# A change to a kernel

A Trainium2 kernel in Tile. Each change is traced through the code before it is run; then its result is given, and at the end why.

## The inputs

From the reference program:

~~~python
D_MODEL = 1024
BATCH = 1
SEQ = 256
DEPTH = 1
HEAD_DIM = 64
N_ATTN_HEADS = (D_MODEL // 2) // HEAD_DIM
ATTN_WIDTH = N_ATTN_HEADS * HEAD_DIM
MOBA_BLOCK = 256
MOBA_TOPK = 3
Q_CHUNK = 128
SGU_WIDTH = D_MODEL // 2
N_SGU_GROUPS = 8
SGU_GROUP_DIM = SGU_WIDTH // N_SGU_GROUPS
SGU_CHUNK = 128
D_FF = 4 * D_MODEL
N_MOD = 6
IN_WIDTH = 3 * ATTN_WIDTH + 2 * SGU_WIDTH + 2 * D_MODEL
EPS = 1e-6
_first_inputs = first_inputs
_narrow_inputs = first_inputs
DEPTH_2 = 2
GRID_W = 64
CTX_LEN = 256
MLA_HEADS = 8
Q_LORA = 256
KV_LORA = 128
QK_NOPE = 64
QK_ROPE = 32
V_HEAD = 64
QK_HEAD = QK_NOPE + QK_ROPE
ROPE_BASE = 10000.0
Q_BLOCK = 128
FNET_GROUPS = 4
FNET_GROUP_DIM = 64
FNET_C = FNET_GROUPS * FNET_GROUP_DIM
CONV_C = 256
CONV_W = 31
N_BRANCH = 3
PEER_HEADS = 8
N_KEYS = 128
N_EXPERTS = N_KEYS * N_KEYS
D_KEY = 128
PEER_TOPK = 16
PEER_CHUNK = 128
KV_IN = KV_LORA + QK_ROPE
REST_SPLITS = [Q_LORA, Q_LORA + FNET_C, Q_LORA + FNET_C + 2 * CONV_C]
def setup_inputs(seed=0):
    out = dict(first_inputs(seed))
    for name, value in second_inputs(seed + 1).items():
        if name != "x":
            out[name + "_2"] = value
    return out
def setup_inputs(seed=0):
    import zlib
    import numpy as np
    out = dict(_drawn_inputs(seed))
    spreads = {}
    factors = {'ctx_2': 8.0,
     'c_ctx_2': 8.0,
     'b_mod_2': 8.0,
     'g_norm1_2': 8.0,
     'g_ckv_2': 8.0,
     'w_ukv_2': 4.322,
     'g_cq_2': 8.0,
     'w_uq_2': 8.0,
     'g_qn_2': 8.0,
     'g_kn_2': 8.0,
     'b_dw_2': 8.0,
     'g_cln_2': 8.0,
     'b_cln_2': 8.0,
     'wb_attn_2': 4.219,
     'g_norm2_2': 8.0,
     'w_query_2': 3.843,
     'sub_keys_2': 3.848,
     'u_tab_2': 4.317,
     'v_tab_2': 3.868}
    for name, (base, spread) in spreads.items():
        noise = np.random.default_rng([zlib.crc32(name.encode()), seed]).standard_normal(out[name].shape)
        drawn = base * np.exp(spread * noise) if base else spread * noise
        out[name] = jnp.asarray(drawn.astype(out[name].dtype))
    for name, factor in factors.items():
        out[name] = (out[name] * factor).astype(out[name].dtype)
    return out
~~~

## The kernel

This version passes the check below. Parts that the changes do not touch are left out, as marked.

~~~python
import copy
from contextlib import contextmanager
import numpy as np
import concourse.bass as bass
import concourse.tile as tile
from concourse import mybir
F32 = mybir.dt.float32
FR = mybir.dt.float32r
BF = mybir.dt.bfloat16
I32 = mybir.dt.int32
U32 = mybir.dt.uint32
AF = mybir.ActivationFunctionType
OP = mybir.AluOpType
AX = mybir.AxisListType
PSUM = bass.MemoryType.PSUM
D = 1024
T = 256
EPS = 1e-6
NEG = -1.0e30
NPICK = 128
NCAND = 112
GATHER = (0,)
# ... lines 23 to 28 stand in the diff
DENSE = ((2, (2, 2, 1)), (2, (2, 2, 2)))
def _cols(v):
    v = np.asarray(v).reshape(-1, 128)
    return v.T
def _chunks(w, nk, cw):
    K, N = w.shape
    a = w.reshape(K // (128 * nk), nk, 128, N // cw, cw).transpose(3, 0, 2, 1, 4)
    return np.ascontiguousarray(a.reshape(N // cw, K // (128 * nk), 128, nk * cw))
def _dft():
    s = np.arange(256)
    ang = 2.0 * np.pi * ((s[:, None] * s[None, :]) % 256) / 256.0
    ct = np.cos(ang) / 16.0
    st = -np.sin(ang) / 16.0
    d = np.arange(64)
    a2 = 2.0 * np.pi * ((d[:, None] * d[None, :]) % 64) / 64.0
    bd = np.zeros((128, 256))
    for b in range(2):
        bd[b * 64:b * 64 + 64, b * 64:b * 64 + 64] = np.cos(a2) / 8.0
# ... lines 47 to 60 left out
def _consts():
# ... lines 62 to 64 left out
    mask = np.concatenate([m, np.zeros((128, 128)), m], 1)
    iota = np.broadcast_to(p[None, :], (128, 128))
    return np.ascontiguousarray(
        np.concatenate([ident, mask, iota, _dft(), _rope()], 1).astype(np.float32))
# ... lines 69 to 71 left out
def _layout(inp):
# ... lines 73 to 87 left out
    add("b_ada", _cols(f["b_ada"][0]))
# ... lines 89 to 93 left out
    for l in range(2):
        s = str(l)
        add("b_mod" + s, _cols(f["b_mod_2"][l]))
# ... lines 97 to 130 left out
        a["wb_fc" + s] = np.ascontiguousarray(np.concatenate(
            [_chunks(f["wb_fnet_2"][l], 2, 256), _chunks(f["wb_conv_2"][l], 2, 256)], 3))
        a["w_out" + s] = _chunks(f["w_out_2"][l], 4, 256)
        a["w_query" + s] = _chunks(f["w_query_2"][l], 4, 256)
        sk = f["sub_keys_2"][l]
        k = np.zeros((128, 8, 256), np.float32)
        for p in range(2):
            k[p * 64:p * 64 + 64, :, p * 128:p * 128 + 128] = sk[:, p].transpose(2, 0, 1)
        a["keys" + s] = np.ascontiguousarray(k.reshape(128, 2, 1024).transpose(1, 0, 2))
        u = f["u_tab_2"][l]
        if l in GATHER:
            a["u" + s] = u
        a["uT" + s] = np.ascontiguousarray(
            u.reshape(128, 128, 8, 128).transpose(0, 3, 2, 1).reshape(128, 128, 1024))
        a["v" + s] = f["v_tab_2"][l]
    return a
class Net:
    def __init__(self, nc, tc, A, wp, cst, pp):
# ... lines 149 to 155 stand in the diff
        self.rank, self.credit = 0, 0.0
        self.low, self.turn, self.ahead, self.hbufs = "V", 0, 0, 1
    def view(self, side):
        v = copy.copy(self)
        v.side = side
        return v
    def ranked(self, steps):
        if not self.rank:
            return next(steps, "end")
        with self.tc.high_priority(offset=self.rank):
            return next(steps, "end")
    def advance(self):
        got = self.ranked(self.steps)
        if isinstance(got, str):
            self.past.add(got)
        return got
    def between(self, work, side, word):
        while word not in side.past:
            got = side.advance()
            self.credit += SHARE[len(side.past) % 2][got is None]
            while self.credit >= 1.0:
                self.credit -= 1.0
                if self.ranked(work) == "end":
                    return
    def until(self, word):
        while word not in self.past:
            self.advance()
    def alongside(self, lead, side, rate):
        credit = 0.0
        while True:
# ... lines 186 to 190 left out
            credit += rate[min(len(side.past), len(rate) - 1)]
            while credit >= 1.0:
                credit -= 1.0
                side.advance()
    def alone(self, lead):
        while self.ranked(lead) != "end":
            pass
# ... lines 198 to 203 left out
    def tile(self, shape, dt=F32, tag=None, bufs=1):
        return self.sb.tile(shape, dt, name=tag, tag=tag, bufs=bufs)
    @contextmanager
    def scope(self, name):
        old = self.sb
        with self.tc.tile_pool(name=name, bufs=1, side=self.side, reuse_waits="tile") as p:
# ... lines 210 to 213 left out
    def psum(self, name):
        with self.tc.tile_pool(name=name, bufs=1, space=PSUM, reuse_waits="tile") as p:
            yield p
    def ps(self, shape=(128, 512), role="ps"):
        p, tag, n = self.roles.get(role, self.roles["ps"])
        return p.tile(list(shape), F32, name=tag, tag=tag, bufs=n)
# ... lines 220 to 224 left out
    def setup(self):
        nc, A = self.nc, self.A
        self.cols = self.cp.tile([128, A["cols"].shape[1]], F32, name="cols")
        self.cst = self.cp.tile([128, C_N], F32, name="cst")
        nrow = A["rows"].shape[0]
        self.rows = self.cp.tile([128, nrow], F32, name="rows")
        self.xT = self.cp.tile([128, 8, T], F32, name="xT")
        self.cT = self.cp.tile([128, 8, T], F32, name="cT")
# ... lines 233 to 240 left out
        for n in (1024, 256):
            t = self.cp.tile([128, 128], F32, name=f"ones{n}")
# ... lines 243 to 245 left out
        self.iota16b = self.cp.tile([128, 16, 16], BF, name="iota16b")
        nc.vector.tensor_copy(self.iota16b, self.bc(io[:, :16], 1, [128, 16, 16]))
        self.eye32 = self.cp.tile([128, 32, 32], BF, name="eye32")
# ... lines 249 to 251 left out
    def bc(ap, axis, shape):
        v = ap.rearrange("p (o a) -> p o a", o=1) if axis == 1 else ap.rearrange("p (a o) -> p a o", o=1)
        return v.to_broadcast(shape)
    def wload(self, ap, n=1024):
        t = self.wp.tile([128, 1024], F32, name="w", tag="w", bufs=3)
        self.nc.sync.dma_start(t[:, :n], ap)
        return t
    def wload_a(self, ap, n):
        if not self.ahead:
            return self.wload(ap, n)
        t = self.tile([128, 768], F32, tag="wa", bufs=2)
        self.nc.sync.dma_start(t[:, :n], ap)
        return t
    def wsplit(self, ap, n=1024, lo_eng=None):
        nc = self.nc
        w = self.wload(ap, n)
        hi = self.wp.tile([128, 1024], FR, name="wh", tag="wh", bufs=3)
        lo = self.wp.tile([128, 1024], FR, name="wl", tag="wl", bufs=3)
# ... lines 270 to 275 stand in the diff
        mm = self.nc.tensor.matmul
        mm(out, a[0], b[0], start=start, stop=False, skip_group_check=True)
        mm(out, a[0], b[1], start=False, stop=False, skip_group_check=True)
        mm(out, a[1], b[0], start=False, stop=stop, skip_group_check=True)
    def mm_feat(self, ps, ap, src, k0, nk, first, last, off=0, n=1024):
        hl = ap if isinstance(ap, tuple) else self.wsplit(ap, n)
        hv, lv = [z[:, off:off + nk * 256].rearrange("p (k c) -> p k c", k=nk) for z in hl]
        for j in range(2):
            s = slice(j * 128, j * 128 + 128)
            for k in range(nk):
                self.mm3(ps[:, j * 256:j * 256 + 256], (hv[:, k, s], lv[:, k, s]),
                         (src[0][:, k0 + k, :], src[1][:, k0 + k, :]), first and j == 0 and k == 0,
                         last and j == 1 and k == nk - 1)
    def proj_feat(self, w, src, nk):
        ps = self.ps()
        nb = w.shape[0]
        for b in range(nb):
            self.mm_feat(ps, w[b], src, b * nk, nk, b == 0, b == nb - 1)
            yield self.step
        return ps
    def proj_tok(self, w, hT):
        ps = self.ps()
        for b in range(2):
            hi, lo = self.wsplit(w[b])
            hv, lv = [z.rearrange("p (k c) -> p k c", k=4) for z in (hi, lo)]
            for tt in range(2):
                s = slice(tt * 128, tt * 128 + 128)
                for k in range(4):
                    self.mm3(ps[:, tt * 256:tt * 256 + 256], (hT[0][:, 4 * b + k, s], hT[1][:, 4 * b + k, s]),
                             (hv[:, k, :], lv[:, k, :]), b == 0 and tt == 0 and k == 0, b == 1 and tt == 1 and k == 3)
            yield self.step
        return ps
    def mods_start(self, name, cname, M):
        nc = self.nc
        ca = self.ca[cname] = self.cp.tile([128, 8, 32], F32, name="ca" + name)
        nc.vector.memset(ca, 0.0)
# ... lines 312 to 320 stand in the diff
                for i in range(2):
                    j = 2 * h + i
                    mul = nc.tensor.matmul(ps[32 * j:32 * j + 32, :], ca[:, k, :], t[h][:, i * 512:i * 512 + 512],
                                           start=(k == 0), stop=(k == 7), skip_group_check=True,
                                           tile_position=(0, 32 * j))
# ... lines 326 to 345 stand in the diff
        t = self.cp.tile([128, 8], F32, name="gs" + g)
        self.nc.vector.scalar_tensor_tensor(t, scale, 1.0, self.col(g, 0, 8), op0=OP.add, op1=OP.mult)
        return t
    def rsqrt(self, r, v, t):
        nc = self.nc
        nc.scalar.activation(t, v, AF.Sqrt)
        nc.vector.reciprocal(r, t)
        nc.vector.tensor_tensor(t, r, r, op=OP.mult)
        nc.vector.scalar_tensor_tensor(t, t, -0.5, v, op0=OP.mult, op1=OP.mult)
        nc.vector.scalar_tensor_tensor(r, t, 1.5, r, op0=OP.add, op1=OP.mult)
    def rstd_b(self, x, nk, n):
        nc = self.nc
        ps = self.ps((128, T))
        for i in range(nk // 2):
            sq = self.mt().rearrange("p (a b) -> p a b", a=2)
            nc.scalar.activation(sq, x[:, 2 * i:2 * i + 2, :], AF.Square)
            for j in range(2):
# ... lines 363 to 368 left out
    def split_tile(self, tag, nk, bufs=1):
        return (self.tile([128, nk, T], FR, tag=tag + "h", bufs=bufs),
                self.tile([128, nk, T], FR, tag=tag + "l", bufs=bufs))
    def norm_mod(self, x, gs, sh, out=None):
# ... lines 373 to 375 left out
        for k in range(8):
            t = self.tile([128, T], F32, tag="nt", bufs=self.dbl)
            nc.vector.scalar_tensor_tensor(t, x[:, k, :], gs[:, k:k + 1], r, op0=OP.mult, op1=OP.mult)
            nc.scalar.activation(hi[:, k, :], t, AF.Identity, bias=sh[:, k:k + 1])
# ... lines 380 to 382 left out
    def split_from(self, hi, lo, src):
        self.nc.scalar.activation(hi, src, AF.Copy)
        self.nc.vector.tensor_tensor(lo, src, hi.bitcast(F32), op=OP.subtract)
    def resid(self, x, ps, f, gate, xin=None):
# ... lines 387 to 395 left out
    def transpose_into(self, ps, src):
        n = src.shape[0]
        self.nc.tensor.transpose(ps, src, self.ident[:n, :n])
# ... lines 399 to 406 left out
    def block1_mix(self, x):
        nc, A = self.nc, self.A
        shift, scale = yield from self.mod("a", 0, 0)
        hT = self.norm_mod(x, self.gs(scale, "g_mix"), shift)
        W = A["w_in"]
        m32 = x
        v = self.tile([128, 2, 512], F32, tag="v1")
        uv = self.tile([128, 8, T], F32, tag="uvqk")
        u, vs = uv[:, 0:4, :], uv[:, 4:8, :].rearrange("p (t a) b -> p t (a b)", t=2)
        for c in range(2):
            ps = yield from self.proj_tok(W[8 + c], hT)
            nc.scalar.activation(vs[:, :, c * 256:c * 256 + 256], ps.rearrange("p (a b) -> p a b", a=2),
                                 AF.Gelu_apprx_tanh)
        for c in range(2):
            self.act_pair(u, c, (yield from self.proj_feat(W[6 + c], hT, 4)), AF.Gelu_apprx_tanh)
        yT = self.split_tile("o", 4)
        self.sgu(u, vs, yT)
        for c in range(2):
            ps = yield from self.proj_tok(W[4 + c], hT)
            nc.scalar.activation(v[:, :, c * 256:c * 256 + 256], ps.rearrange("p (a b) -> p a b", a=2), AF.Copy)
        for c in range(4):
            pg = yield from self.proj_feat(W[14 + c], hT, 4)
            sg = self.mt()
# ... lines 430 to 436 stand in the diff
        sig = self.tile([128, 8, T], F32, tag="sgsig")
# ... lines 438 to 446 stand in the diff
            pr = slice(2 * c, 2 * c + 2)
            ps = yield from self.proj_feat(A["w_pa"][c], oT, 4)
            t = self.mt()
            nc.vector.tensor_tensor(t, ps, self.flat(sig[:, pr, :]), op=OP.mult)
            nc.vector.tensor_tensor(t, t, self.flat(m32[:, pr, :]), op=OP.add)
            self.split_from(self.flat(m[0][:, pr, :]), self.flat(m[1][:, pr, :]), t)
        for c in range(4):
            self.resid(x, (yield from self.proj_feat(A["w_out"][c], m, 4)), c, gate, A["xT"])
    def block1_ffn(self):
        with self.scope("b1f"), self.psum("acc") as pool:
            yield from self._block1_ffn(self.xT, pool)
    def _block1_ffn(self, x, pool):
        nc, A = self.nc, self.A
        shift = (yield from self.mod("a", 1, 0))[1]
        scale, gate = yield from self.mod("a", 2, 0)
        hT = self.norm_mod(x, self.gs(scale, "g_ffn"), shift)
        acc = pool.tile([128, 8, T], F32, name="acc")
        ps = yield from self.proj_feat(A["w_ff1"][0], hT, 4)
        for i in range(16):
# ... lines 466 to 469 left out
            self.split_from(self.flat(hl[0]), self.flat(hl[1]), r)
            if i + 1 < 16:
                ps = yield from self.proj_feat(A["w_ff1"][i + 1], hT, 4)
            for j in range(2):
                hi, lo = self.wsplit(A["w_ff2"][2 * i + j])
                for d in range(8):
                    s = slice(d * 128, d * 128 + 128)
# ... lines 477 to 479 left out
        self.add_acc(x, acc, gate)
        r = self.rstd_b(x, 8, 1024)
        for k in range(8):
            nc.vector.scalar_tensor_tensor(x[:, k, :], x[:, k, :], self.col("g_final", k), r,
                                           op0=OP.mult, op1=OP.mult)
    def add_acc(self, x, acc, g):
        for d in range(8):
            self.nc.vector.scalar_tensor_tensor(x[:, d, :], acc[:, d, :], g[:, d:d + 1], x[:, d, :],
                                                op0=OP.mult, op1=OP.add)
    def softmax_rows(self, p, src, scale):
        nc = self.nc
        st = self.tile([128, 4], F32, tag="st", bufs=4)
        nc.vector.tensor_reduce(st[:, 0:1], src, axis=AX.X, op=OP.max)
        nc.vector.tensor_scalar(st[:, 1:2], st[:, 0:1], -scale, None, op0=OP.mult)
        nc.scalar.activation(p, src, AF.Exp, bias=st[:, 1:2], scale=scale, accum_out=st[:, 2:3])
        nc.vector.reciprocal(st[:, 3:4], st[:, 2:3])
        nc.vector.tensor_scalar(p, p, st[:, 3:4], None, op0=OP.mult)
# ... lines 497 to 529 stand in the diff
        k = st.shape[1]
        w = self.tile([128, 2, 16], F32, tag="rstw", bufs=2)
        self.nc.vector.tensor_scalar(w[:, 0, :k], st, 1.0 / n, EPS, op0=OP.mult, op1=OP.add)
        self.rsqrt(st, w[:, 0, :k], w[:, 1, :k])
    def sgu(self, u, vs, yT):
        nc, A = self.nc, self.A
        sg = self.tile([128, 8, T], F32, tag="sgsig")
        ws = self.flat(sg[:, 0:4, :]).rearrange("p (a b) -> p a b", a=8)
        nc.scalar.dma_start(ws.rearrange("p a b -> p (a b)"), A["w_sgu"])
        nc.gpsimd.affine_select(ws, ws, pattern=[[0, 8], [1, 128]], compare_op=OP.is_ge, fill=0.0, base=0,
                                channel_multiplier=-1)
        bs = self.flat(sg[:, 4:6, :]).rearrange("p (a b) -> p a b", a=4)
        b = A["b_sgu"]
        for e in range(2):
            nc.scalar.dma_start(bs[e * 64:e * 64 + 64], bass.AP(
                tensor=b.tensor, offset=b.offset + e * 128, ap=[[0, 64], [256, 4], [1, 128]]))
        gr = self.flat(sg[:, 6:8, :])
        g = A["g_sgu"]
# ... lines 548 to 555 left out
        for f in range(4):
            ps = self.ps((128, T))
            for e in range(2):
                g = 2 * f + e
                for tt in range(2):
                    nc.tensor.matmul(ps[e * 64:e * 64 + 64, tt * 128:tt * 128 + 128],
                                     vs[:, tt, g * 64:g * 64 + 64], ws[:, g, :], start=True, stop=True,
                                     skip_group_check=True)
# ... lines 564 to 567 left out
            self.split_from(yT[0][:, f, :], yT[1][:, f, :], z)
# ... lines 569 to 601 left out
    def latent(self, l, kps, qps):
# ... lines 603 to 620 left out
        for f in range(3 if qps is not None else 1):
            pt = self.ps((128, T), "pt")
            for tt in range(2):
                self.transpose_into(pt[:, tt * 128:tt * 128 + 128], cn[:, tt, f * 128:f * 128 + 128])
            g = self.col("g_ckv" + s) if f == 0 else self.col("g_cq" + s, f - 1)
            nc.vector.tensor_scalar(cT[:, f, :], pt, g, None, op0=OP.mult)
        return cT, cn, st
    def four_keys(self, l, lat, rope, hh, kT, v):
# ... lines 629 to 631 left out
        wk = self.wload_a(A["w_ukv" + s][hh, 0], 512)
        for tt in range(2):
# ... lines 634 to 641 left out
            ps = self.ps(role="sc")
# ... lines 643 to 645 left out
            nc.scalar.activation(v[:, tt], pv[:, :, 64:128], AF.Copy)
# ... lines 647 to 651 left out
    def four_queries(self, l, lat, rope, hh, qT):
# ... lines 653 to 655 left out
        wq = self.wload_a(A["w_uq" + s][hh, 0], 768)
        for tt in range(2):
# ... lines 658 to 660 left out
            ps = self.ps((128, 384), "sc")
# ... lines 662 to 673 left out
    def heads_T(self, src, dst, t0, g):
        pt = self.ps(role="pt")
        for h in range(4):
            self.transpose_into(pt[0:96, h * 128:h * 128 + 128], src[:, h, :])
        self.nc.vector.tensor_scalar(dst[0:96, :, t0:t0 + 128], pt[0:96].rearrange("p (h t) -> p h t", h=4), g,
                                     None, op0=OP.mult)
    def attend(self, qT, keys, oT, hh):
        nc = self.nc
        nk = 2 * len(keys)
        for p2 in range(2):
            hp = 2 * hh + p2
            po_t = self.ps((128, T), "po")
            for e in range(2):
                yield None
                h = 2 * p2 + e
                pT = self.tile([128, nk, T], F32, tag="cpq", bufs=self.cpqs)
                for qt in range(2):
                    ps = self.ps((128, nk * 128), "sc")
                    for i, (kT, _) in enumerate(keys):
                        nc.tensor.matmul(ps[:, i * 256:i * 256 + 256], qT[0:96, h, qt * 128:qt * 128 + 128],
                                         kT[0:96, h, :], start=True, stop=True, skip_group_check=True)
                    p = self.tile([128, nk * 128], F32, tag="prob", bufs=2)
                    self.softmax_rows(p, ps, 96.0 ** -0.5)
                    pt = self.ps((128, nk * 128), "pt")
                    for b in range(nk):
                        self.transpose_into(pt[:, b * 128:b * 128 + 128], p[:, b * 128:b * 128 + 128])
                    nc.scalar.activation(pT[:, :, qt * 128:qt * 128 + 128],
                                         pt.rearrange("p (b t) -> p b t", b=nk), AF.Copy)
                r = slice(e * 64, e * 64 + 64)
                for b in range(nk):
                    nc.tensor.matmul(po_t[r, :], keys[b // 2][1][:, b % 2, h, :], pT[:, b, :], start=(b == 0),
                                     stop=(b == nk - 1), skip_group_check=True)
            o = self.tile([128, T], F32, tag="ao")
            nc.scalar.activation(o, po_t, AF.Copy)
            self.split_from(oT[0][:, hp, :], oT[1][:, hp, :], o)
    def fourier(self, zf, fT):
# ... lines 710 to 713 left out
        for k in range(2):
# ... lines 715 to 718 left out
            nc.scalar.activation(self.flat(ab[k]), ps, AF.Copy)
        ps = self.ps()
        for k in range(2):
            n = 0
            for tt in range(2):
                for i in range(2):
                    nc.tensor.matmul(ps[:, k * 256:k * 256 + 256], ab[k][:, tt, i * 128:i * 128 + 128],
                                     ct[:, tt, i, :], start=(n == 0), stop=(n == 3), skip_group_check=True)
                    n += 1
        f32 = self.mt()
        nc.scalar.activation(f32, ps, AF.Copy)
        self.split_from(self.flat(fT[0]), self.flat(fT[1]), f32)
    def conv(self, l, up, acc, cvT):
# ... lines 732 to 747 left out
        for c in range(2):
            nc.vector.tensor_tensor(acc[:, c, :], acc[:, c, :], r, op=OP.mult)
            nc.scalar.activation(acc[:, c, :], acc[:, c, :], AF.Silu, bias=self.col("b_cln" + s, c),
                                 scale=self.col("g_cln" + s, c))
        self.split_from(cvT[0], cvT[1], acc)
    def keys_only(self, l, x, m, kc, vc):
        with self.scope("keys"):
            shift, scale = yield from self.mod(l, 0, m)
            hT = self.norm_mod(x, self.gs(scale, "g_norm1" + str(l)), shift)
            ps = yield from self.proj_tok(self.A["w_in" + str(l)][0], hT)
            cp = self.tile([128, 2, 256], F32, tag="cp1")
            self.nc.scalar.activation(self.flat(cp), ps, AF.Copy)
            lat = self.latent(l, cp, None)
            for hh in range(2):
                yield from self.four_keys(l, lat, None, hh, kc[:, 4 * hh:4 * hh + 4, :], vc[:, :, 4 * hh:4 * hh + 4, :])
# ... lines 763 to 765 left out
    def _mixer(self, l, x, m, given, own, xin):
        nc, A, s = self.nc, self.A, str(l)
        shift, scale = yield from self.mod(l, 0, m)
        hT = self.norm_mod(x, self.gs(scale, "g_norm1" + s), shift)
        W = A["w_in" + s]
        cp = self.tile([128, 2, 2, 256], F32, tag="cpq", bufs=self.cpqs)
        for i in range(2):
            ps = yield from self.proj_tok(W[i], hT)
            nc.scalar.activation(self.flat(cp[:, i]), ps, AF.Copy)
        rope = self.rope_tables(l) if own else None
        if self.ahead:
            zf, cacc = self.tile([128, 2, T], F32, tag="zf"), self.tile([128, 2, T], F32, tag="cacc")
        else:
            zq = self.tile([128, 4, T], F32, tag="q4")
            zf, cacc = zq[:, 0:2, :], zq[:, 2:4, :]
        up = self.tile([128, 2, T + 30], F32, tag="up")
        nc.vector.memset(up, 0.0)
        ca, sg = self.mt(), self.mt()
        nc.scalar.activation(ca, (yield from self.proj_feat(W[3], hT, 4)), AF.Copy)
        nc.scalar.activation(sg, (yield from self.proj_feat(W[4], hT, 4)), AF.Sigmoid)
        nc.vector.tensor_tensor(up[:, :, 15:15 + T], ca.rearrange("p (a b) -> p a b", a=2),
                                sg.rearrange("p (a b) -> p a b", a=2), op=OP.mult)
        nc.scalar.activation(self.flat(zf), (yield from self.proj_feat(W[2], hT, 4)), AF.Copy)
        lat = self.latent(l, cp[:, 0], cp[:, 1])
        sig = self.tile([128, 8, T], F32, tag="sig")
        m32 = x if xin is not None else self.tile([128, 8, T], F32, tag="m32")
        oT = self.split_tile("o", 4)
# ... lines 793 to 800 stand in the diff
                    kx = self.tile([128, 4, T], F32, tag="k4", bufs=self.hbufs)
                    vx = self.tile([128, 2, 4, 64], F32, tag="v4", bufs=self.hbufs)
                    keys = [(kc[:, hs, :], vc[:, :, hs, :]), (kx, vx)]
                else:
                    keys = [(kc[:, hs, :], vc[:, :, hs, :])]
                yield from self.four_keys(l, lat, rope, hh, *keys[-1])
                yield from self.four_queries(l, lat, rope, hh, qT)
                yield from self.attend(qT, keys, oT, hh)
        def branches():
            for c in range(4):
                self.act_pair(sig, c, (yield from self.proj_feat(W[5 + c], hT, 4)), AF.Sigmoid)
            for g in range(2):
                bT = self.split_tile("fc", 2)
                if g == 0:
                    self.fourier(zf, bT)
                else:
                    yield from self.conv(l, up, cacc, bT)
                for c in range(4):
                    sg = self.mt()
                    nc.scalar.activation(sg, (yield from self.proj_feat(W[9 + 4 * g + c], hT, 4)), AF.Sigmoid)
                    ps = self.ps()
                    self.mm_feat(ps, A["wb_fc" + s][c, 0][:, g * 512:g * 512 + 512], bT, 0, 2, True, True, n=512)
                    mv = self.flat(m32[:, 2 * c:2 * c + 2, :])
                    if g == 0:
                        nc.vector.tensor_tensor(mv, ps, sg, op=OP.mult)
                    else:
                        nc.vector.tensor_tensor(sg, ps, sg, op=OP.mult)
                        nc.vector.tensor_tensor(mv, mv, sg, op=OP.add)
                    yield self.step
# ... lines 830 to 836 stand in the diff
        mT = self.split_tile("h", 8)
        for c in range(4):
            pr = slice(2 * c, 2 * c + 2)
            ps = yield from self.proj_feat(A["wb_attn" + s][c], oT, 4)
            t = self.mt()
            nc.vector.tensor_tensor(t, ps, self.flat(sig[:, pr, :]), op=OP.mult)
            nc.vector.tensor_tensor(t, t, self.flat(m32[:, pr, :]), op=OP.add)
            self.split_from(self.flat(mT[0][:, pr, :]), self.flat(mT[1][:, pr, :]), t)
        for c in range(4):
            self.resid(x, (yield from self.proj_feat(A["w_out" + s][c], mT, 4)), c, gate, xin)
    def top16(self, a, vals, idx, clobber=True):
        nc = self.nc
        nc.vector.max(vals[:, 0:8], a)
        nc.vector.max_index(idx[:, 0:8], vals[:, 0:8], a)
        b = a if clobber else self.tile([128, 128], F32, tag="t16", bufs=2)[:, :a.shape[1]]
        nc.vector.match_replace(b, vals[:, 0:8], a, -3.0e38)
        nc.vector.max(vals[:, 8:16], b)
        nc.vector.max_index(idx[:, 8:16], vals[:, 8:16], b)
    def route(self, l, hT, outs):
        nc, A, s = self.nc, self.A, str(l)
        q = self.tile([128, 8, T], F32, tag="q")
        for c in range(4):
            self.act_pair(q, c, (yield from self.proj_feat(A["w_query" + s][c], hT, 4)), AF.Copy)
# ... lines 860 to 866 left out
        for tt in range(2):
            v16 = self.tile([128, 8, 2, 16], F32, tag="v16")
            i16 = self.tile([128, 8, 2, 16], U32, tag="i16")
            for hp in range(4):
                yield None
                ps = self.ps()
                for e in range(2):
                    h = 2 * hp + e
                    nc.tensor.matmul(ps[:, e * 256:e * 256 + 256], q[:, h, tt * 128:tt * 128 + 128],
                                     keys[h // 4][:, h % 4, :], start=True, stop=True, skip_group_check=True)
                sc = self.mt().rearrange("p (a b) -> p a b", a=4)
                nc.scalar.activation(self.flat(sc), ps, AF.Copy)
                for e in range(2):
                    yield None
                    for p in range(2):
                        self.top16(sc[:, 2 * e + p, :], v16[:, 2 * hp + e, p, :], i16[:, 2 * hp + e, p, :])
# ... lines 883 to 930 left out
    def gather_route(self, l, x, m):
# ... lines 932 to 936 left out
        with self.scope("route"):
            routes = self.routes(keep)
            shift = (yield from self.mod(l, 1, m))[1]
            scale = (yield from self.mod(l, 2, m))[0]
            hT = self.norm_mod(x, self.gs(scale, "g_norm2" + s), shift)
            for tt in range(2):
                for f in range(2):
                    ps = self.ps()
                    for k in range(4):
                        for i in range(2):
                            nc.tensor.matmul(ps[:, k * 128:k * 128 + 128],
                                             hT[i][:, 4 * f + k, tt * 128:tt * 128 + 128].bitcast(F32),
                                             self.ident, start=(i == 0), stop=(i == 1), skip_group_check=True)
                    nc.scalar.activation(ht[tt][:, f * 512:f * 512 + 512], ps, AF.Copy)
# ... lines 951 to 967 left out
    def gather(self, s, x, gcol, picks):
        nc, A = self.nc, self.A
        for tt in range(2):
            eidi, eidT, ht, gate = picks[tt]
            sc = self.tile([128, 128], F32, tag="sdot")
            for k in range(128):
                ut, _ = self.fetch(A["u" + s], eidi[:, k:k + 1])
                j = self.tile([128, 512], F32, tag="gz", bufs=2).bitcast(BF)
                nc.vector.scalar_tensor_tensor(j, ut, 1.0, ht, op0=OP.mult, op1=OP.mult,
                                               accum_out=sc[:, k:k + 1])
                yield None
            act = self.tile([128, 128], F32, tag="act")
            nc.scalar.activation(act, sc, AF.Gelu_apprx_tanh)
# ... lines 981 to 985 left out
            for q in range(2):
                ga = self.ps()
                for b in range(4):
# ... lines 989 to 993 left out
                    for m in range(8):
# ... lines 995 to 1000 left out
                        for e in range(2):
                            for n in range(2):
                                c = 64 * n + 32 * e
                                mul = nc.tensor.matmul(ga[c:c + 32, :], Z[:, e, m, :],
                                                       vt[e][0][:, n * 512:n * 512 + 512], start=(mm == 0),
                                                       stop=(mm == 31), skip_group_check=True, tile_position=(0, c))
# ... lines 1007 to 1010 left out
                nc.scalar.activation(g, ga, AF.Copy)
# ... lines 1012 to 1020 left out
    def peer_dense(self, l, x, m, ahead, units):
        nc, A, s = self.nc, self.A, str(l)
        with self.scope("peerd"):
# ... lines 1024 to 1026 left out
            shift = (yield from self.mod(l, 1, m))[1]
            scale, gcol = yield from self.mod(l, 2, m)
            with self.scope("early") as early:
                pre = [early.tile([128, 16, T], F32, name="G", tag="G", bufs=units[0]) for _ in range(ahead)]
                with self.scope("route") as rp:
# ... lines 1032 to 1036 left out
                    for tt in range(2):
                        ts = slice(tt * 128, tt * 128 + 128)
                        i12, gate = routes[tt]
                        pt = self.ps((128, 384))
                        for p in range(2):
                            self.transpose_into(pt[:, p * 128:p * 128 + 128], i12[:, p, :])
                        self.transpose_into(pt[:, 256:384], gate.rearrange("p h k -> p (h k)"))
                        for p in range(2):
                            nc.vector.tensor_copy(iT[:, p, ts], pt[:, p * 128:p * 128 + 128])
                        nc.vector.tensor_copy(gT[:, ts], pt[:, 256:384])
# ... lines 1047 to 1052 left out
    def dense(self, s, hT, iT, gp, pre, pools, units, x, gcol):
# ... lines 1054 to 1068 left out
        def gate_rows(q, t0, n):
# ... lines 1070 to 1072 left out
            isl = slice(q * NI, q * NI + NI)
            for u in range(t0, t0 + n, TG):
                ps = self.ps(role="pt")
                for v in range(u, u + TG, TB):
# ... lines 1077 to 1079 left out
                    ts = slice(v, v + TB)
# ... lines 1081 to 1085 left out
                    for j in range(TB):
                        o = (v - u + j) * NI
                        for i in range(3):
                            nc.tensor.matmul(ps[:, o:o + NI], ohB[:, :, j], A3[:, i, :, j], start=(i == 0),
                                             stop=(i == 2), skip_group_check=True)
                pv = ps.rearrange("p (t h i) -> p h i t", h=2, i=16)
                for h in range(2):
                    nc.scalar.activation(G[2 * q + h][:, :, u:u + TG], pv[:, h], AF.Copy)
        def scores(j, a, role):
            ps = self.ps(role=role)
            for e in range(2):
                hi, lo = self.wsplit(A["uT" + s][2 * j + e])
                for k in range(8):
                    ks = slice(k * 128, k * 128 + 128)
# ... lines 1100 to 1103 left out
        def weights(j, a):
# ... lines 1105 to 1108 left out
            self.split_from(wh, wl, a)
            return wh, wl
        def outputs(j, wh, wl):
            for e in range(2):
                i = 2 * j + e
                hi, lo = self.wsplit(A["v" + s][i * 128:i * 128 + 128, :], lo_eng=nc.gpsimd)
                es = slice(e * 256, e * 256 + 256)
                for d in range(8):
                    ds = slice(d * 128, d * 128 + 128)
# ... lines 1118 to 1125 left out
        with self.psum("pre") as pool:
            self.roles["pre"] = (pool, "pre", 2)
# ... lines 1128 to 1135 left out
        with self.psum("acc") as pool:
            acc = pool.tile([128, 8, T], F32, name="acc")
            yield from score_of(0)
            for j in range(NP):
                w = weights(j, A2[j])
                yield from score_of(j + 1)
                yield from outputs(j, *w)
                for q in range(1, 4):
                    n = 16 * q - start[q]
                    if start[q] <= j < 16 * q:
                        gate_rows(q, (j - start[q]) * (T // n), T // n)
            self.add_acc(x, acc, gcol)
    def dump(self, name, t):
        if "dbg_" + name in self.A:
            self.nc.sync.dma_start(self.A["dbg_" + name], t.rearrange("p a b -> p (a b)"))
    def context(self, pool, kc, vc):
        self.rank = RANK[2]
        self.roles = {"ps": (pool, "psc", 2), "pt": (pool, "ptc", 1), "po": (pool, "poc", 1)}
        yield from self.mixer(0, self.cT, 1, lambda: (kc, vc), False, self.A["cT"])
        yield "mixed"
        self.dump("c1", self.cT)
        self.roles = {"ps": (self.pp, "gacc", 1)}
        with self.scope("peer"):
            picks = yield from self.gather_route(0, self.cT, 1)
            yield "routed"
            self.rank = 0
            gcol = (yield from self.mod(0, 2, 1))[1]
            with self.scope("gather"):
                yield from self.gather("0", self.cT, gcol, picks)
        self.dump("c2", self.cT)
        with self.scope("kv1") as p:
            self.vc1 = p.tile([128, 2, 8, 64], F32, name="vc1")
            yield from self.keys_only(1, self.cT, 1, self.cT, self.vc1)
            yield "keys"
    def run(self):
# ... lines 1171 to 1176 stand in the diff
        with self.scope("kv0") as kp:
            kc, vc = kp.tile([128, 8, T], F32, name="kc0"), kp.tile([128, 2, 8, 64], F32, name="vc0")
# ... lines 1179 to 1184 stand in the diff
                self.between(work, c, "routed")
# ... lines 1186 to 1191 stand in the diff
            self.dump("x0", self.xT)
            with self.psum("pa") as pool:
                self.roles.update(sc=(pool, "sc", 2), pt=(pool, "ptx", 1), po=(pool, "po", 1))
                self.ahead, self.mts, self.hbufs, self.dbl = MIX[0]
                self.low = LOW[2]
                self.alongside(self.mixer(0, self.xT, 0, lambda: (kc, vc), True), c, PACE[2])
            self.dump("x1", self.xT)
        self.low = LOW[3]
        self.mts, self.dbl = 4, 2
        self.roles = main
        self.alongside(self.peer_dense(0, self.xT, 0, *DENSE[0]), c, PACE[3])
        self.dump("x2", self.xT)
        self.roles = dict(main)
        with self.psum("pa") as pool:
# ... lines 1206 to 1211 stand in the diff
            self.alongside(self.mixer(1, self.xT, 0, given, True), c, PACE[4])
        self.dump("x3", self.xT)
        c.until("end")
        self.roles = main
        self.low = LOW[5]
        self.alone(self.peer_dense(1, self.xT, 0, *DENSE[1]))
        with self.scope("out"):
            self.store()
    def store(self):
        nc, A = self.nc, self.A
        for tt in range(2):
            o = self.tile([128, 1024], F32, tag="out", bufs=2)
            for f in range(2):
                ps = self.ps()
                for k in range(4):
                    self.transpose_into(ps[:, k * 128:k * 128 + 128],
                                        self.xT[:, 4 * f + k, tt * 128:tt * 128 + 128])
                nc.scalar.activation(o[:, f * 512:f * 512 + 512], ps, AF.Copy)
            nc.sync.dma_start(A["out"][tt * 128:tt * 128 + 128, :], o)
def build(nc, tc, A):
    with tc.tile_pool(name="cst", bufs=1) as cst, tc.tile_pool(name="wp", bufs=1) as wp, \
            tc.tile_pool(name="pp", bufs=1, space=PSUM) as pp:
        Net(nc, tc, A, wp, cst, pp).run()
# ... lines 1235 to 1250 left out
~~~

## The check

Each version is built for the chip and then run in the instruction-level simulator with its race detector on. The run must end, and the outputs must be finite and agree with the reference within bounds. A version can fail by a data race, a semaphore race, a deadlock, NaN or inf, wrong values, a read of memory that it has not written, or a refusal by the build. The simulator fills memory that was never written with NaN and refuses most reads of bytes that still belong to an earlier tile. Tile gives a tile its slot at its first write; tiles of one tag take their slots in the order in which the code first writes them, while other ready work may be reordered; a deadlock over slots is found when the kernel is built.

## Change 1, to the kernel above

~~~diff
--- before.py
+++ after.py
@@ -23,6 +23,7 @@
 PACE = ((1, 1, 1), (1, 2, 1.4), (1, 1, 1.0), (1, 1.3, 1.0), (1, 1, 0.8))
 LOW = (("P", "V"), "VP", "V", "V", "VP", "V")
 MIX = ((1, 2, 1, 1), (0, 4, 1, 2))
+MODS = (0.4, 0.1, 0.3)
 RANK = (0, 0, 0)
 SHARE = ((0.3, 1.0), (0.5, 1.2))
 MTS = (3, 2)
@@ -149,7 +150,7 @@
         self.nc, self.tc, self.A = nc, tc, A
         self.wp, self.cp, self.pp, self.sb = wp, cst, pp, None
         self.side = "left"
-        self.roles = {"ps": (pp, "ps", 2), "pt": (pp, "pg", 1), "po": (pp, "gacc", 1)}
+        self.roles = {"ps": (pp, "ps", 2), "pt": (pp, "pg", 1), "po": (pp, "ps", 2), "mods": (pp, "gacc", 1)}
         self.step, self.mark, self.mts = None, None, 4
         self.M, self.ca, self.cpqs = {}, {}, 1
         self.steps, self.past, self.dbl = None, set(), 2
@@ -270,6 +271,11 @@
         self.step = nc.scalar.activation(hi[:, :n], w[:, :n], AF.Copy)
         self.turn += 1
         eng = lo_eng or (nc.gpsimd if self.low[self.turn % len(self.low)] == "P" else nc.vector)
+        bg = self.ahead_mods
+        bg["credit"] += bg["rate"]
+        while bg["credit"] >= 1.0:
+            bg["credit"] -= 1.0
+            next(bg["steps"], None)
         eng.tensor_tensor(lo[:, :n], w[:, :n], hi[:, :n].bitcast(F32), op=OP.subtract)
         return hi, lo
     def mm3(self, out, a, b, start, stop):
@@ -312,9 +318,9 @@
         nc.scalar.activation(ca[:, :, 0:M], self.col(cname, 0, 8 * M).rearrange("p (k m) -> p k m", m=M), AF.Silu)
     def mods(self, w, bias, ca, M, g):
         nc = self.nc
-        out = self.M[bias, g] = self.cp.tile([128, M, 16], F32, name=f"mod_{bias}{g}")
+        out = self.cp.tile([128, M, 16], F32, name=f"mod_{bias}{g}")
         bp = COLS[bias][0]
-        ps = self.ps()
+        ps = self.ps(role="mods")
         for k in range(8):
             t = [self.wload(w[k, :, 2 * g + h, :]) for h in range(2)]
             for h in (1, 0):
@@ -326,20 +332,24 @@
             yield None
         r = self.wp.tile([128, 1024], F32, name="w", tag="w", bufs=3)[:, 0:512]
         nc.scalar.activation(r, ps, AF.Copy)
-        p2 = self.ps()
+        p2 = self.ps(role="mods")
         for b in range(4):
             nc.tensor.transpose(p2[:, b * 128:b * 128 + 128], r[:, b * 128:b * 128 + 128], self.ident)
         pv = p2.rearrange("p (b j m) -> p j b m", b=4, j=4)
         bv = self.cols[:, bp + g * 16:bp + g * 16 + 16].rearrange("p (j b) -> p j b", j=4)
         for m in range(M):
             nc.vector.tensor_tensor(out[:, m, :].rearrange("p (j b) -> p j b", j=4), pv[:, :, :, m], bv, op=OP.add)
-    def mod(self, l, g, m):
-        key = ("b_ada" if l == "a" else f"b_mod{l}", g)
-        if key not in self.M:
+        self.M[bias, g] = out
+    def vectors(self):
+        for l, g in ((0, 0), ("a", 0), (0, 1), (0, 2), ("a", 1), ("a", 2), (1, 0), (1, 1), (1, 2)):
             if l == "a":
                 yield from self.mods(self.A["w_ada"], "b_ada", self.ca["c"], 1, g)
             else:
                 yield from self.mods(self.A[f"w_mod{l}"], f"b_mod{l}", self.ca["c2"], 2, g)
+    def mod(self, l, g, m):
+        key = ("b_ada" if l == "a" else f"b_mod{l}", g)
+        while key not in self.M:
+            yield next(self.ahead_mods["steps"])
         v = self.M[key][:, m, :]
         return v[:, 0:8], v[:, 8:16]
     def gs(self, scale, g):
@@ -430,7 +440,6 @@
             nc.scalar.activation(sg, pg, AF.Sigmoid)
             ps = yield from self.proj_feat(A["w_ps"][c], yT, 4)
             nc.vector.tensor_tensor(self.flat(m32[:, 2 * c:2 * c + 2, :]), ps, sg, op=OP.mult)
-        yield from self.mod("a", 1, 0)
         qk = self.tile([128, 8, T], F32, tag="uvqk")
         for c in (0, 2, 1, 3):
             self.act_pair(qk, c, (yield from self.proj_feat(W[c], hT, 4)), AF.Copy)
@@ -438,9 +447,7 @@
         for c in range(4):
             self.act_pair(sig, c, (yield from self.proj_feat(W[10 + c], hT, 4)), AF.Sigmoid)
         oT = self.split_tile("o", 4)
-        yield from self.mod("a", 2, 0)
         yield from self.attn1(qk, v, oT)
-        yield from self.mod(1, 0, 0)
         gate = (yield from self.mod("a", 1, 0))[0]
         m = self.split_tile("h", 8)
         for c in range(4):
@@ -497,33 +504,37 @@
     def attn1(self, qk, v, oT):
         nc = self.nc
         mask = self.cst[:, C_MASK:C_MASK + 384]
-        for hp in range(4):
-            po_t = self.ps((128, T), "po")
-            for e in range(2):
-                yield None
-                h = 2 * hp + e
-                r = slice(e * 64, e * 64 + 64)
-                q, k = qk[r, hp, :], qk[r, 4 + hp, :]
-                ps = self.ps((128, 384), "sc")
-                nc.tensor.matmul(ps[:, 0:128], q[:, 0:128], k[:, 0:128], start=True, stop=True)
-                nc.tensor.matmul(ps[:, 128:384], q[:, 128:256], k, start=True, stop=True)
-                s = self.tile([128, 384], F32, tag="prob", bufs=2)
-                nc.vector.scalar_tensor_tensor(s, ps, 0.125, mask, op0=OP.mult, op1=OP.add)
-                self.softmax_rows(s[:, 0:128], s[:, 0:128], 1.0)
-                self.softmax_rows(s[:, 128:384], s[:, 128:384], 1.0)
-                pt = self.ps((128, 384), "pt")
-                for b in range(3):
-                    self.transpose_into(pt[:, b * 128:b * 128 + 128], s[:, b * 128:b * 128 + 128])
-                pT = self.tile([128, 384], F32, tag="probT")
-                nc.scalar.activation(pT, pt, AF.Copy)
-                vc = slice(h * 64, h * 64 + 64)
-                nc.tensor.matmul(po_t[r, :], v[:, 0, vc], pT[:, 0:256], start=True, stop=False,
-                                 skip_group_check=True)
-                nc.tensor.matmul(po_t[r, 128:256], v[:, 1, vc], pT[:, 256:384], start=False, stop=True,
-                                 skip_group_check=True)
-            o = self.tile([128, T], F32, tag="ao")
-            nc.scalar.activation(o, po_t, AF.Copy)
-            self.split_from(oT[0][:, hp, :], oT[1][:, hp, :], o)
+        def probs(h):
+            r = slice(h % 2 * 64, h % 2 * 64 + 64)
+            q, k = qk[r, h // 2, :], qk[r, 4 + h // 2, :]
+            ps = self.ps((128, 384), "sc")
+            nc.tensor.matmul(ps[:, 0:128], q[:, 0:128], k[:, 0:128], start=True, stop=True)
+            nc.tensor.matmul(ps[:, 128:384], q[:, 128:256], k, start=True, stop=True)
+            s = self.tile([128, 384], F32, tag="prob", bufs=2)
+            nc.vector.scalar_tensor_tensor(s, ps, 0.125, mask, op0=OP.mult, op1=OP.add)
+            self.softmax_rows(s[:, 0:128], s[:, 0:128], 1.0)
+            self.softmax_rows(s[:, 128:384], s[:, 128:384], 1.0)
+            return s
+        s = probs(0)
+        for h in range(8):
+            yield None
+            nxt = probs(h + 1) if h < 7 else None
+            if h % 2 == 0:
+                po = self.ps((128, T), "po")
+            pt = self.ps((128, 384), "pt")
+            for b in range(3):
+                self.transpose_into(pt[:, b * 128:b * 128 + 128], s[:, b * 128:b * 128 + 128])
+            pT = self.tile([128, 384], F32, tag="probT")
+            nc.scalar.activation(pT, pt, AF.Copy)
+            vc, r = slice(h * 64, h * 64 + 64), slice(h % 2 * 64, h % 2 * 64 + 64)
+            nc.tensor.matmul(po[r, :], v[:, 0, vc], pT[:, 0:256], start=True, stop=False, skip_group_check=True)
+            nc.tensor.matmul(po[r, 128:256], v[:, 1, vc], pT[:, 256:384], start=False, stop=True,
+                             skip_group_check=True)
+            if h % 2 == 1:
+                o = self.tile([128, T], F32, tag="ao")
+                nc.scalar.activation(o, po, AF.Copy)
+                self.split_from(oT[0][:, h // 2, :], oT[1][:, h // 2, :], o)
+            s = nxt
     def tok_stats(self, src, st, i, n):
         self.nc.scalar.activation(self.mt()[:, :n], src, AF.Square, accum_out=st[:, i:i + 1])
     def rstd_of(self, st, n):
@@ -793,8 +804,6 @@
         def attention():
             kc, vc = given()
             for hh in range(2):
-                if hh == 1 and not self.ahead:
-                    yield from self.mod(l, 2, m)
                 hs = slice(4 * hh, 4 * hh + 4)
                 qT = self.tile([128, 4, T], F32, tag="q4", bufs=self.hbufs)
                 if own:
@@ -830,7 +839,6 @@
         if self.ahead:
             yield from attention()
         yield from branches()
-        yield from self.mod(l, 1, m)
         if not self.ahead:
             yield from attention()
         gate = (yield from self.mod(l, 1, m))[0]
@@ -1171,6 +1179,7 @@
         self.setup()
         self.mods_start("2", "c2", 2)
         self.mods_start("1", "c", 1)
+        self.ahead_mods = {"steps": self.vectors(), "credit": 0.0, "rate": 0.0}
         c = self.view("right")
         c.mts, c.dbl = 3, 1
         main = dict(self.roles)
@@ -1179,6 +1188,7 @@
             with self.psum("pc") as pool:
                 c.steps = c.context(pool, kc, vc)
                 self.alone(c.mod(0, 0, 1))
+                self.ahead_mods["rate"] = MODS[0]
                 self.low, c.low = LOW[0]
                 self.mts, c.mts = MTS
                 work = self.block1()
@@ -1186,6 +1196,9 @@
                 self.alongside(work, c, PACE[0])
                 c.until("mixed")
             self.low, self.mts = LOW[1], 4
+            self.alone(self.mod("a", 2, 0))
+            self.roles["mods"] = main["mods"] = (self.pp, "pg", 1)
+            self.ahead_mods["rate"] = MODS[1]
             work = self.block1_ffn()
             self.between(work, c, "routed")
             self.alongside(work, c, PACE[1])
@@ -1206,6 +1219,8 @@
             self.roles.update(sc=(pool, "sc", 2), pt=(pool, "ptx", 1), po=(pool, "po", 1))
             self.ahead, self.mts, self.hbufs, self.dbl = MIX[1]
             self.low = LOW[4]
+            self.alone(self.mod(1, 0, 0))
+            self.ahead_mods["rate"] = MODS[2]
             def given():
                 c.until("keys")
                 return self.cT, c.vc1
~~~

### Trace

1. The hunks, in order.
 - `MODS` holds rates 0.4, 0.1 and 0.3.
 - `roles`: `po` moves from tag `gacc` to tag `ps` (2 slots). `mods` is new, on tag `gacc` (1 slot).
 - `wsplit` runs background steps between the `hi` write and the `lo` write.
 - `mods`/`vectors`/`mod`: one shared generator makes all nine vectors, and `self.M` is filled at the end of each.
 - `block1`: three early `mod` calls go.
 - `attn1` is pipelined one head ahead, with tags `ps`, `prob`, `probT`, `pg`.
 - Mixer: two early `mod` calls go.
 - `run`: creates the generator, sets the rates, forces `("a", 2)` and later `(1, 0)`, and moves role `mods` from `gacc` to `pg`.

2. PSUM space. `pp` holds `ps` 2, `pg` 1, `gacc` 1, which is four banks. `pc` adds `psc` 2, `ptc` 1, `poc` 1, giving eight. The Trainium skill's PSUM page gives 8 banks of 2 KiB per partition, so the total fits and is unchanged.

3. Does `next(bg["steps"])` inside `wsplit` re-enter the generator? `mods` calls `wload`, `ps`, matmul, transpose and `tensor_tensor`, never `wsplit`. Closed. `ahead_mods` is set before `c = self.view("right")`, and a shallow copy shares that dict and `M`. The first `wsplit` comes after the assignment. Closed.

4. Slots of tag `w` (3) during one background step. `wsplit` holds its `w` until `lo` is written. A plain step adds two tiles, three in all. A finishing step adds `r` plus the next vector's two, four in all. `r` is freed by its four transposes, which do not need `lo`. The fourth tile therefore finds a slot. Closed.

5. `attn1`. There is no `sc` role in block 1, so scores fall back to `ps`. `probs(0)` and `probs(1)` take the two slots. `po` is first written once the scores of head 0 are read by `scalar_tensor_tensor`. At h=1, `po` holds one slot and `probs(2)` takes the other; at h=7 there is no further `probs`. `prob` has two live tiles, h and h+1, in two slots; `probs(h+2)` waits only for the transposes of h. Head h covers partitions `h % 2 * 64`, and both halves are written before the copy at odd h. Closed.

6. Who fills `M` before a read? `mod` loops `while key not in self.M`. The list holds each (l, g) once, every l from 0, "a", 1 and g from 0 to 2, so the generator supplies any key asked for. Values are the same as before.

7. When does a vector count as finished? `self.M[bias, g] = out` is followed by no yield. The same `next` runs on into the next `mods`: `ps = self.ps(role="mods")`, two `wload` calls, the k=0 matmuls, then `yield None`. So whenever `M` gains a key, the next vector's accumulator is already open with only k=0 of 8 written.

8. Apply this to `self.alone(self.mod("a", 2, 0))`. The `next` that sets `("b_ada", 2)` also opens `(1, 0)`, provided it had not been reached. Role `mods` is still (`pp`, `gacc`, 1) at that moment, as `self.roles["mods"] = ... "pg"` is the following line. The open tile B for `(1, 0)` sits in the only `gacc` slot. It still needs k=1 to 7, the copy to `r`, and its release. The role change affects only tiles made later. If the background had already passed `("a", 2)`, B was still opened under `gacc`, since that role held throughout.

9. Who else uses `gacc`? After `yield "mixed"`, `context` sets `self.roles = {"ps": (self.pp, "gacc", 1)}`. In `gather_route`, `norm_mod`, the h transposes and `route` all take `self.ps()` from this one slot. Tiles of one tag are first written in code order, and B's first write precedes these. Hence the first of them waits for B's release.

10. Can B finish while `c` waits? B's k=1 needs two tiles of tag `w` whose loads come later in code. The rate is 0.1, so the next step comes after about ten `wsplit` calls and seven further steps after about seventy. Meanwhile `route` runs `proj_feat(A["w_query" + s][c], hT, 4)`: two `wsplit` calls for each of four chunks, eight in all. Each writes a `wh` and a `wl` tile, released only by its matmuls. Those matmuls need `hT` and a `gacc` slot, both behind B.

11. Slots of `wh`: 3. The first three of `route`'s splits fill them as they interleave with block 1's, whose own tiles pass through. The fourth cannot write `hi`, so its `w` tile stays held. Block 1's following splits come after it in tag order and stop too; their `w` tiles fill the three slots of `w`. B's k=1 loads are behind them. The cycle is: B needs `w`, `w` needs `wh`, `wh` needs route's matmuls, these need `gacc`, and `gacc` needs B.

12. Could `route` already be over before that point? `between(work, c, "routed")` can carry `c` past "mixed" during block 1. The rate is then 0.4 and `mods` uses `gacc` as well. By step 7 a vector is always open, so `rstd_b` or a query chunk is again written after an open B. The remaining steps cost up to about twenty splits, against three slots of `wh`. Intermediate interleavings could let one B close early, but its successor opens at once in the same slot and stands before the next query chunk. The exact pacing depends on lines left out; both branches lead to the same cycle.

13. Remaining places. Before `(1, 0)` is forced the second time, `mods` is on `pg`, which `main` also uses for `pt`. `gate_rows` and routing take `role="pt"` or `ps` tiles. An open `mods` tile on `pg` could hold back `gate_rows` in the same manner; this is met later. The `norm_mod` and `gs` values are unchanged.

14. Weighing. Races are unlikely, since Tile orders each tile's accesses, and the values are the same sums. The fault met first is a one-slot PSUM tag held by a partly accumulated vector whose remaining loads come later in code than `c`'s work waiting for that slot. The forecast is that the build finds a deadlock over slots.

Verdict before the run: it deadlocks (chance of passing: 6 in 100).

### Result

The version deadlocked.

~~~text
DeadlockException: Deadlock detected!
Tile gacc_4281 (needed by I-4306, InstMatmult from kernel.py::283) is waiting for a slot of tag 'gacc' (without tag= or offset=, a tile's tag is its name) of pool 'pp' (bufs=1); all of that tag's slots are held by gacc_4296.
Tile w_4469 (needed by I-4470, InstDMACopy from kernel.py::258) is waiting for a slot of tag 'w' (without tag= or offset=, a tile's tag is its name) of pool 'wp' (bufs=3); all of that tag's slots are held by w_4432, w_4462, w_4467.
Tile wh_4434 (needed by I-4436, InstActivation from kernel.py::271) is waiting for a slot of tag 'wh' (without tag= or offset=, a tile's tag is its name) of pool 'wp' (bufs=3); all of that tag's slots are held by wh_4284, wh_4364, wh_4404.
If the tiles on a line above must be live at the same time, raise bufs= for their tag or give some of them another tag.
  line 1262, in kernel: with _tile.TileContext(nc, schedule_with_timeline_sim=True) as tc:
~~~

## Trying a fix

Steps 7, 11 and 12: gacc_4296 is an open `mods` accumulator in `gacc`; gacc_4281, a projection of `c`, waits. The wh and w lines are step 11's blockage. `mods` needs a slot nobody shares: `pg`, with `pt` moved away in block 1; step 13's overlap needs a closed pause.

~~~diff
--- before.py
+++ after.py
@@ -151,5 +151,5 @@
         self.wp, self.cp, self.pp, self.sb = wp, cst, pp, None
         self.side = "left"
-        self.roles = {"ps": (pp, "ps", 2), "pt": (pp, "pg", 1), "po": (pp, "ps", 2), "mods": (pp, "gacc", 1)}
+        self.roles = {"ps": (pp, "ps", 2), "pt": (pp, "ps", 2), "po": (pp, "ps", 2), "mods": (pp, "pg", 1)}
         self.step, self.mark, self.mts = None, None, 4
         self.M, self.ca, self.cpqs = {}, {}, 1
@@ -322,4 +322,5 @@
         bp = COLS[bias][0]
         ps = self.ps(role="mods")
+        self.ahead_mods["open"] = True
         for k in range(8):
             t = [self.wload(w[k, :, 2 * g + h, :]) for h in range(2)]
@@ -341,4 +342,6 @@
             nc.vector.tensor_tensor(out[:, m, :].rearrange("p (j b) -> p j b", j=4), pv[:, :, :, m], bv, op=OP.add)
         self.M[bias, g] = out
+        self.ahead_mods["open"] = False
+        yield None
     def vectors(self):
         for l, g in ((0, 0), ("a", 0), (0, 1), (0, 2), ("a", 1), ("a", 2), (1, 0), (1, 1), (1, 2)):
@@ -1180,5 +1183,5 @@
         self.mods_start("2", "c2", 2)
         self.mods_start("1", "c", 1)
-        self.ahead_mods = {"steps": self.vectors(), "credit": 0.0, "rate": 0.0}
+        self.ahead_mods = {"steps": self.vectors(), "credit": 0.0, "rate": 0.0, "open": False}
         c = self.view("right")
         c.mts, c.dbl = 3, 1
@@ -1198,5 +1201,5 @@
             self.low, self.mts = LOW[1], 4
             self.alone(self.mod("a", 2, 0))
-            self.roles["mods"] = main["mods"] = (self.pp, "pg", 1)
+            main["pt"] = (self.pp, "pg", 1)
             self.ahead_mods["rate"] = MODS[1]
             work = self.block1_ffn()
@@ -1213,4 +1216,8 @@
         self.mts, self.dbl = 4, 2
         self.roles = main
+        self.alone(self.mod(1, 0, 0))
+        while self.ahead_mods["open"]:
+            next(self.ahead_mods["steps"])
+        self.ahead_mods["rate"] = 0.0
         self.alongside(self.peer_dense(0, self.xT, 0, *DENSE[0]), c, PACE[3])
         self.dump("x2", self.xT)
~~~

`gacc` now serves only `c`, and `mods` has `pg` alone wherever its tile can stay open; before the first dense phase it is closed and paused, with `(1, 0)` ready for `keys_only`. PSUM stays at eight banks. The new risk is `attn1`, where scores, transposes and `po` share two `ps` slots; only `po` stays open across a head, so one remains. Left-out `pt` users or a hidden later fault weigh against. Chance of passing: 80 in 100.

The patched version passed the check.

The run confirms that the patched version builds and passes the check; it was not run on a chip. The patch cures the fault. It gives up the separate `pt` slot in block 1 and any background steps of `mods` during the first dense phase, and it prepares `(1, 0)` before that phase. No run tested the change of roles or the pause alone, so neither is proven necessary.

## Why change 1 failed

The deciding rule stands under "The check": tiles of one tag are first written in code order, and a tile gets its slot at that write. A tile left open in a one-slot tag is therefore safe only if its remaining work waits for nothing behind the next tile of that tag.

Before the change, `wsplit` ran no background steps, and `po`, then on `gacc`, was finished without any weight load.

On a chip. The build stops while the instructions are being ordered, so no program exists and nothing reaches a chip.

The trace in hindsight. The forecast was right. Steps 7, 9, 11 and 12 decided it: until role `mods` moves to `pg`, each finished accumulator is followed at once by a new open one in `gacc`, and a projection of `c` waits behind it. The "whenever" of step 7 and the "always" of step 12 leave out the last vector, `(1, 2)`, after which none opens. The path of steps 8 and 10 ("The rate is 0.1") is likely not the one met: ids 4281 to 4470 fit about one background step per two or three splits, the 0.4 rate of step 12. Step 10 also has B waiting for "k=1"; the ids suggest k=2. Step 11's "first three of `route`'s splits" is a guess; the message gives only wh_4284, wh_4364 and wh_4404. The trace missed that the holder opened inside the blocked projection's own `wsplit`. Step 4 closed tag `w` too early: it counted one split's tile, and at the stop w_4432 and w_4462 fit two splits' tiles, so a plain background step asked for a fourth slot. Step 12 rested on left-out pacing lines. Step 13 speaks of `(1, 0)` being forced a "second time", but the change forces it once, before the second mixer. As to its `pg` doubt, the patched version closes and pauses `mods` before the first dense phase.

To carry over. When background steps are run inside a helper, check whether one can leave a tile open that takes the last free slot of a tag which other work, the helper's caller included, has still to write. Then check whether finishing that tile needs anything that waits, directly or through the slots of other tags, for that other work.
